# A change to a kernel

A Trainium2 kernel in raw Bass. Each change is traced through the code before it is run; then its result is given, and at the end why.

## The inputs

From the reference program:

~~~python
D_MODEL = 1024
BATCH = 1
SEQ = 256
DEPTH = 2
GRID_W = 64
N_MIXERS = 2
NORM_EPS = 1e-6
ROPE_THETA = 10000.0
RET_HEADS = 4
RET_DK = 256
RET_DV = 512
RET_QK = RET_HEADS * RET_DK
RET_V = RET_HEADS * RET_DV
RET_CHUNK = 128
ATT_HEADS = 8
ATT_KV_HEADS = 2
ATT_HD = 128
ATT_GROUP = ATT_HEADS // ATT_KV_HEADS
ATT_Q = ATT_HEADS * ATT_HD
ATT_KV = ATT_KV_HEADS * ATT_HD
Q_BLOCK = 128
D_FF = 2816
N_EXPERTS = 8
TOP_K = 2
D_FF_EXPERT = 3584
kernel_name = 'hybrid_retention_gqa_moe_adaln_encoder'
_drawn_inputs = setup_inputs
def setup_inputs(seed: int = 0) -> dict:
    key = jax.random.key(seed)
    ks = iter(jax.random.split(key, 40))
    D = D_MODEL
    def nrm(shape, scale):
        return jax.random.normal(next(ks), shape, jnp.float32) * scale
    def gain(n):
        return 1.0 + nrm((n,), 0.02)
    a = 5.0 + jnp.arange(RET_HEADS, dtype=jnp.float32)
    base_logit = jnp.log(2.0 ** a - 1.0)
    inp = {}
    inp['x'] = nrm((BATCH, SEQ, D), 1.0)
    inp['c'] = nrm((BATCH, D), 1.0)
    inp['l0_ada_w'] = nrm((D, 6 * D), 0.5 * D ** -0.5)
    inp['l0_ada_b'] = nrm((6 * D,), 0.01)
    inp['l0_norm1_g'] = gain(D)
    inp['l0_norm2_g'] = gain(D)
    inp['l0_ret_w_in'] = nrm((D, 2 * RET_QK + 2 * RET_V), D ** -0.5)
    inp['l0_ret_decay_logit'] = base_logit[None, :] + nrm((2, RET_HEADS), 0.01)
    inp['l0_ret_gn_g'] = gain(RET_V)
    inp['l0_ret_w_out'] = nrm((RET_V, D), RET_V ** -0.5)
    inp['l0_ffn_w_gate'] = nrm((D, D_FF), D ** -0.5)
    inp['l0_ffn_w_up'] = nrm((D, D_FF), D ** -0.5)
    inp['l0_ffn_w_down'] = nrm((D_FF, D), D_FF ** -0.5)
    inp['l1_ada_w'] = nrm((D, 6 * D), 0.5 * D ** -0.5)
    inp['l1_ada_b'] = nrm((6 * D,), 0.01)
    inp['l1_norm1_g'] = gain(D)
    inp['l1_norm2_g'] = gain(D)
    inp['l1_attn_w_qkv'] = nrm((D, ATT_Q + 2 * ATT_KV), D ** -0.5)
    inp['l1_attn_q_norm_g'] = gain(ATT_HD)
    inp['l1_attn_k_norm_g'] = gain(ATT_HD)
    inp['l1_attn_w_out'] = nrm((ATT_Q, D), ATT_Q ** -0.5)
    inp['l1_moe_w_router'] = nrm((D, N_EXPERTS), D ** -0.5)
    inp['l1_moe_b_router'] = nrm((N_EXPERTS,), 0.01)
    inp['l1_moe_w_gate'] = nrm((N_EXPERTS, D, D_FF_EXPERT), D ** -0.5)
    inp['l1_moe_w_up'] = nrm((N_EXPERTS, D, D_FF_EXPERT), D ** -0.5)
    inp['l1_moe_w_down'] = nrm((N_EXPERTS, D_FF_EXPERT, D), D_FF_EXPERT ** -0.5)
    inp['final_ada_w'] = nrm((D, 2 * D), 0.5 * D ** -0.5)
    inp['final_ada_b'] = nrm((2 * D,), 0.01)
    inp['final_norm_g'] = gain(D)
    return inp
def setup_inputs(seed=0):
    import zlib
    import numpy as np
    out = dict(_drawn_inputs(seed))
    spreads = {}
    factors = {'l0_ada_b': 3.97,
     'l0_norm1_g': 5.802,
     'l0_norm2_g': 5.995,
     'l0_ret_gn_g': 6.686,
     'l1_ada_b': 4.733,
     'l1_norm1_g': 8.0,
     'l1_norm2_g': 18.632,
     'l1_attn_q_norm_g': 8.0,
     'l1_attn_k_norm_g': 8.0,
     'l1_moe_b_router': 29.209,
     'final_ada_b': 4.39,
     'final_norm_g': 7.756}
    for name, (base, spread) in spreads.items():
        noise = np.random.default_rng([zlib.crc32(name.encode()), seed]).standard_normal(out[name].shape)
        drawn = base * np.exp(spread * noise) if base else spread * noise
        out[name] = jnp.asarray(drawn.astype(out[name].dtype))
    for name, factor in factors.items():
        out[name] = (out[name] * factor).astype(out[name].dtype)
    return out
~~~

## The kernel

This version passes the check below. Parts that the changes do not touch are left out, as marked.

~~~python
from contextlib import ExitStack
import numpy as np
import concourse.bass as bass
from concourse import mybir
P = 128
D = 1024
SEQ = 256
TT = SEQ // P
KT = D // P
GRID_W = 64
RH, RDK, RDV = 4, 256, 512
RQK, RV = RH * RDK, RH * RDV
W_IN = 2 * RQK + 2 * RV
AH, AKV, AHD = 8, 2, 128
QKV = (AH + 2 * AKV) * AHD
FF = 2816
E = 8
# ... lines 18 to 30 left out
CB = 512
# ... lines 32 to 44 left out
U_MOE = U_AOUT + 2 * (D // CB)
# ... lines 46 to 49 left out
SLOTS = 128
# ... lines 51 to 62 left out
C_ONE = C_ID + P
# ... lines 64 to 71 left out
def shape_constants():
# ... lines 73 to 77 left out
    tok = np.arange(SEQ)
    pos = [(tok // GRID_W).astype(np.float32), (tok % GRID_W).astype(np.float32)]
# ... lines 80 to 98 left out
def encoder(nc, x, l0_ada_w, l0_ada_b, l0_norm2_g, l0_ret_w_in, l0_ret_decay_logit,
# ... lines 100 to 104 left out
    with ctx:
# ... lines 106 to 158 left out
        hT_hi = at("hT_hi", [KT, SEQ], R, F32R)
        hT_lo = at("hT_lo", [KT, SEQ], R + 8 * KW, F32R)
# ... lines 161 to 205 left out
        hl = at("hl", [TT, D], R + 24 * KW, F32R)
# ... lines 207 to 231 left out
        wr_hl = at("wr_hl", [KT, 2 * E], R + 59 * KW, F32R)
        pos = at("pos", [TT, 2 * E], R + 57 * KW)
        rsm = at("rsm", [TT, 10, 8], R + 53 * KW)
        ridx = at("ridx", [TT, 8], R + 54 * KW, U32)
        rtab = at("rtab", [2 * N_TAB + 8], R + 55 * KW)
        rflag = at("rflag", [4, 8], R + 56 * KW)
        brt = at("brt", [E], R + 61 * KW + 128)
        assert base + 4 * (R + 64 * KW) <= nc.sbuf_usable_end, (base + 4 * (R + 64 * KW), nc.sbuf_usable_end)
        bank = ctx.enter_context(nc.psum_tensor("bank", [P, 8, 512], F32))
# ... lines 241 to 250 left out
        ones = cst[:, C_ONE:C_ONE + P]
# ... lines 252 to 262 left out
        pre_load = [sem(f"pre_load{i}") for i in range(2 * KT)]
# ... lines 264 to 295 left out
        hT_hi_done = sem("hT_hi_done")
# ... lines 297 to 346 left out
        r_mm = sem("r_mm")
# ... lines 348 to 350 left out
        r_rank = sem("r_rank")
        r_meta = sem("r_meta")
        hh_done = sem("hh_done")
        hl_done = sem("hl_done")
# ... lines 355 to 370 left out
        hrow_out = sem("hrow_out")
# ... lines 372 to 415 left out
        def _(sp):
# ... lines 417 to 426 left out
            sp.sem_inc(hT_hi_done, 4)
# ... lines 428 to 440 left out
            def load_ada(c, half, w, bias, col, more=0):
                sp.wait_ge(a_free[half], c + 1 + more)
                sp.dma_start(ada_w[:, half], rows(w)[:, AK * half:AK * half + AK, bass.ds(col, AC)]).then_inc(a_load[half], 16)
                if half == 0:
                    sp.dma_start(ada_b[0:1, :], bias.unsqueeze(0)[:, bass.ds(col, AC)]).then_inc(a_load[half], 16)
            def load_pre(half, k):
                src = rows(l0_ada_w)[:, k, 0:2 * D].rearrange("p (s n) -> p s n", s=2)
                sp.dma_start(pre_w[half][:, k], src[:, :, half * HALF:(half + 1) * HALF]).then_inc(pre_load[half * KT + k], 16)
# ... lines 449 to 451 left out
            sp.dma_start(vecs[:, :, :], columns.rearrange("p (a k) -> p a k", k=KT)).then_inc(c_in, 16)
# ... lines 453 to 555 left out
        def _(pool):
            nc.gpsimd.memset(ada_b[:, :], 0.0).then_inc(b_zero, 1)
            n_link = [0]
            def link(ins):
                n_link[0] += 1
                ins.then_inc(p_link, 1)
                pool.wait_ge(p_link, n_link[0])
# ... lines 563 to 604 left out
            for n, tab in ((1, ktab), (0, qtab)):
                gain = again[:, n, :].rearrange("p (f s i) -> p f s i", f=2, s=2)
                for i, c0 in enumerate((C_AC, C_AS)):
                    for t in range(TT):
                        trig = cst[:, c0 + t * 64:c0 + (t + 1) * 64].rearrange("p (f i) -> p f i", f=2)
                        nc.gpsimd.tensor_tensor(tab[:, i, t, :].rearrange("p (f s i) -> p f s i", f=2, s=2), gain,
                                                trig.unsqueeze(2).to_broadcast([P, 2, 2, 32]), ALU.mult).then_inc(tab_done, 1)
# ... lines 612 to 618 left out
            pool.wait_ge(r_mm, 1)
# ... lines 620 to 624 left out
            pool.wait_ge(hrow_out, 32)
# ... lines 626 to 631 left out
            with pool.Fori(1, passes) as w:
# ... lines 633 to 644 left out
                nc.gpsimd.tensor_scalar(snext[:, 0:1], snext[:, 0:1], float(NOWHERE), None, ALU.add).then_inc(snext_done, 1)
# ... lines 646 to 659 left out
            for t in range(TT):
# ... lines 661 to 667 left out
                nc.gpsimd.tensor_tensor(moe[:, t, :], moe[:, t, :], ysec[t][:, :], ALU.add).then_inc(y_sum, 1)
        @block.scalar
        def _(act):
            n_link = [0]
            def link(ins):
                n_link[0] += 1
                ins.then_inc(s_link, 1)
                act.wait_ge(s_link, n_link[0])
# ... lines 676 to 700 left out
            def high_T(s, tiles=(0, 1)):
                for i in range(2 * tiles[0], 2 * tiles[-1] + 2):
                    act.wait_ge(tr_done, 4 * s + i + 1)
                    t, g = i // 2, i % 2
                    nc.scalar.copy(hT_hi[:, 4 * g:4 * g + 4, t * P:(t + 1) * P],
                                   bank[:, 4 + i, :].rearrange("p (k n) -> p k n", k=4)).then_inc(hT_hi_done, 1)
# ... lines 707 to 784 left out
            def g_roots(h):
                act.wait_ge(mv_done, h + 1)
                i = slice(2 * h, 2 * h + 2)
# ... lines 788 to 825 left out
            nc.scalar.copy(ones_r[:, :], ones)
# ... lines 827 to 835 left out
            def half_square(t, n):
                act.wait_ge(resid, 1 + 2 * t + n)
                cols = slice(n * CB, (n + 1) * CB)
# ... lines 839 to 884 left out
            def head_roots(i):
                act.wait_ge(hsum, i + 1)
                hd = slice(AH, AH + AKV) if i == 0 else slice(4 * i - 4, 4 * i)
# ... lines 888 to 948 left out
            for h in range(AH):
# ... lines 950 to 958 left out
                if h == 4:
                    act.wait_ge(r_in, 32)
                    nc.scalar.copy(wr_hl[:, :, 0:E], wr[:, :, :]).then_inc(r_w, 1)
# ... lines 962 to 965 left out
            def copy_rows(t):
                act.wait_ge(h_ready, 2 * 3 + t + 1)
                act.dma_start(h_dram[t * P:(t + 1) * P, :], hs[:, t, :]).then_inc(hrow_out, 16)
                nc.scalar.copy(hh[:, t, :], hs[:, t, :]).then_inc(hh_done, 1)
            def high_e(b, more=0, occ=0):
                act.wait_ge(w_load[b % RING], 32 * (b // RING + 1) + occ * 32)
                nc.scalar.copy(hi_e(b), stage[:, b % RING, :]).then_inc(hi_done, 1)
            high_e(U_MOE)
            norm(3, (10, 12), (0,))
            copy_rows(0)
            high_T(3, (0,))
            norm(3, (10, 12), (1,))
            high_T(3, (1,))
            copy_rows(1)
            act.wait_ge(w_used, RING + U_AOUT + 4)
            high_e(U_MOE + 1)
            high_e(U_MOE + 2)
# ... lines 983 to 991 stand in the diff
            def take_rows(w):
                act.wait_ge(g_tr, w + 1)
                act.wait_ge(w_used, w * UNITS_ITEM + (RING + U_MOE - 4))
                nc.scalar.copy(hg_hi[:, :, :], bank[:, 6:8, :].rearrange("p b (k n) -> p (b k) n", k=4)).then_inc(hg_hi_done, 1)
            def take_index(w, first=False):
                act.wait_ge(put_tr, w + 1)
                if first:
# ... lines 999 to 1010 left out
            def take_down(n):
                act.wait_ge(dn_w, n + 1)
                cols = slice(n * CB, (n + 1) * CB)
# ... lines 1014 to 1018 left out
            def chunk(b, n, more, occ):
                for k in range(4):
                    high_e(b + k, more, occ)
                e_high_act(n - 1)
                high_e(b + 4, more, occ)
                high_e(b + 5, more, occ)
                e_silu_step(n, more + (RING + b + 2))
            def middle(w, first=2):
# ... lines 1027 to 1032 stand in the diff
            e_silu_step(0, RING + U_MOE + 2)
            for k in range(2, 4):
                high_e(U_MOE + 4 + k)
            e_high_act(0)
            take_index(0, True)
            high_e(U_MOE + 8)
            high_e(U_MOE + 9)
            e_silu_step(1, RING + U_MOE + 6)
# ... lines 1041 to 1045 left out
            with act.Fori(1, passes) as w:
# ... lines 1047 to 1049 left out
                high_e(b, m, o)
                high_e(b + 1, m, o)
                take_rows(w)
                high_e(b + 2, m, o)
                high_e(b + 3, m, o)
                e_high_act(o - 1)
                high_e(b + 4, m, o)
                high_e(b + 5, m, o)
                e_silu_step(o, m + (RING + b + 2))
                b = U_MOE + 4
                for k in range(4):
                    high_e(b + k, m, o)
                take_out(w, m + (RING + U_MOE + 4))
                e_high_act(o)
                high_e(b + 4, m, o)
                high_e(b + 5, m, o)
# ... lines 1066 to 1071 left out
            high_e(U_END - 2, m, o)
            high_e(U_END - 1, m, o)
# ... lines 1074 to 1087 left out
        def _(dve):
            n_link = [0]
            def link(ins):
                n_link[0] += 1
                ins.then_inc(v_link, 1)
                dve.wait_ge(v_link, n_link[0])
# ... lines 1094 to 1101 left out
            def ada(c, half, more=0, split=None):
# ... lines 1103 to 1106 left out
                for j in range(AK):
                    k = AK * half + j
                    ins = nc.vector.scalar_tensor_tensor(out=acc, in0=ada_w[:, half, j, :], scalar=cact[:, k:k + 1],
                                                         in1=acc if k else ada_b[:, :], op0=ALU.mult, op1=ALU.add)
                    if k < KT - 1:
                        ins.then_inc(a_step, 1)
                        dve.wait_ge(a_step, (KT - 1) * c + k + 1 + more * (KT - 1))
# ... lines 1114 to 1116 left out
                    if split is not None and j == 1:
                        ada_low(split, more)
                dve.sem_inc(a_free[half], 1)
            def scale(s, took):
# ... lines 1121 to 1124 left out
                nc.vector.scalar_tensor_tensor(out=m[:, 1, :], in0=m[:, 1, :], scalar=1.0, in1=normg[:, :],
                                               op0=ALU.add, op1=ALU.mult).then_inc(scale_done, 1)
            def norm(s, after=(0, 0)):
# ... lines 1128 to 1136 left out
                for t in range(TT):
# ... lines 1138 to 1141 left out
                    nc.vector.scalar_tensor_tensor(out=hs[:, t, :], in0=hs[:, t, :], scalar=rstd[:, t:t + 1],
                                                   in1=m[:, 0, :], op0=ALU.mult, op1=ALU.add).then_inc(h_ready, 1)
            def low_T(s, tiles=(0, 1)):
                for i in range(2 * tiles[0], 2 * tiles[-1] + 2):
                    dve.wait_ge(hT_hi_done, 4 * s + i + 1)
                    t, g = i // 2, i % 2
                    nc.vector.tensor_tensor(hT_lo[:, 4 * g:4 * g + 4, t * P:(t + 1) * P],
                                            bank[:, 4 + i, :].rearrange("p (k n) -> p k n", k=4),
                                            hT_hi[:, 4 * g:4 * g + 4, t * P:(t + 1) * P].bitcast(F32),
                                            ALU.subtract).then_inc(hT_done, 1)
            def residual(s, order, used):
                m = mods[:, s % 2, 2]
                for (n, t, src), u in zip(order, used):
                    cols = slice(n * CB, (n + 1) * CB)
                    if u is None:
# ... lines 1157 to 1160 left out
                    nc.vector.tensor_tensor(xs[:, t, cols], xs[:, t, cols], hs[:, t, cols], ALU.add).then_inc(resid, 1)
            def pre(half, ks):
                acc = pre_sum(half)
                for k in ks:
                    dve.wait_ge(pre_load[half * KT + k], 16)
                    if k == 0:
                        ins = nc.vector.tensor_scalar(acc, pre_w[half][:, k], cact[:, k:k + 1], None, ALU.mult)
                    else:
                        ins = nc.vector.scalar_tensor_tensor(out=acc, in0=pre_w[half][:, k], scalar=cact[:, k:k + 1],
                                                             in1=acc, op0=ALU.mult, op1=ALU.add)
                    if k < KT - 1:
                        ins.then_inc(p_step, 1)
                        dve.wait_ge(p_step, (KT - 1) * half + k + 1)
                    else:
                        ins.then_inc(p_acc, 1)
            def columns_pre(half):
                b, ks = COL_BANK[half], slice(AK * half, AK * half + AK)
                dve.wait_ge(p_sum, half + 1)
                nc.vector.tensor_tensor(pm[:, 0, ks], bank[:, b, 0:AK], vecs[:, 2, ks], ALU.add)
                link(nc.vector.scalar_tensor_tensor(out=pm[:, 2, ks], in0=bank[:, b, AK:2 * AK], scalar=1.0,
                                                    in1=vecs[:, 3, ks], op0=ALU.add, op1=ALU.add))
                nc.vector.tensor_tensor(pm[:, 1, ks], pm[:, 2, ks], vecs[:, 1, ks], ALU.mult).then_inc(p_col, 1)
                dve.wait_ge(p_col, half + 1)
            def full_pre(half, k):
                dve.wait_ge(xT_out, 4)
                j = AK * half + k
                link(nc.vector.tensor_scalar(yT[:, k, :], (xT0, xT1)[half][:, k, :], pm[:, 1, j:j + 1], pm[:, 0, j:j + 1], ALU.mult, ALU.add))
            def low_pre(half, k):
                j = AK * half + k
                dve.wait_ge(h0_hi, j + 1)
                nc.vector.tensor_tensor(hT_lo[:, j, :], yT[:, k, :], hT_hi[:, j, :].bitcast(F32),
# ... lines 1192 to 1198 left out
            pre(0, range(1, KT))
# ... lines 1200 to 1224 left out
            def decay_arg(h):
                link(nc.vector.tensor_scalar(dec[:, h], dst[:, 0], decln[:, h:h + 1], None, ALU.mult))
                nc.vector.scalar_tensor_tensor(out=dec[:, h], in0=dst[:, 1], scalar=decln[:, RH + h:RH + h + 1],
                                               in1=dec[:, h], op0=ALU.mult, op1=ALU.add).then_inc(arg_done, 1)
# ... lines 1229 to 1245 left out
            def weight(h):
                dve.wait_ge(sc_done, h + 1)
                dve.wait_ge(dec_done, h + 1)
                nc.vector.scalar_tensor_tensor(out=dec[:, h], in0=bank[:, 6, :], scalar=float(RDK) ** -0.5,
# ... lines 1250 to 1317 left out
            def seam_add(t, n):
                cols = slice(n * CB, (n + 1) * CB)
                nc.vector.tensor_tensor(xs[:, t, cols], xs[:, t, cols], hs[:, t, cols], ALU.add).then_inc(resid, 1)
# ... lines 1321 to 1323 left out
            def seam_shift(s, t):
                dve.wait_ge(root_done, 2 * s + t + 1)
                link(nc.vector.reciprocal(rstd[:, t:t + 1], root[:, t:t + 1]))
                for n in range(2):
                    cols = slice(n * CB, (n + 1) * CB)
                    nc.vector.scalar_tensor_tensor(out=hs[:, t, cols], in0=hs[:, t, cols], scalar=rstd[:, t:t + 1],
                                                   in1=mods[:, s % 2, 0, cols], op0=ALU.mult,
                                                   op1=ALU.add).then_inc((h_half, h_ready)[n], 1)
            def out_scale(t, n):
                dve.wait_ge(scale_done, 2)
                dve.wait_ge(resid, 1 + 2 * t + n)
                cols = slice(n * CB, (n + 1) * CB)
# ... lines 1336 to 1356 left out
            def f_low_act(cc, dst=faT_lo, part=faT_hi):
                dve.wait_ge(f_hi, cc + 1)
                nc.vector.tensor_tensor(dst[:, :, :], bank[:, 2, :].rearrange("p (k n) -> p k n", k=2),
                                        part[:, :, :].bitcast(F32), ALU.subtract).then_inc(f_lo, 1)
            def f_units(it, q, between=None):
# ... lines 1362 to 1365 left out
                if between is not None:
# ... lines 1367 to 1414 left out
            def ada_step(c, k):
# ... lines 1416 to 1421 left out
                ins = nc.vector.scalar_tensor_tensor(out=acc, in0=ada_w[:, half, k % AK, :], scalar=cact[:, k:k + 1],
                                                     in1=acc if k else ada_b[:, :], op0=ALU.mult, op1=ALU.add)
                if k < KT - 1:
                    ins.then_inc(a_step, 1)
                    dve.wait_ge(a_step, (KT - 1) * c + k + 1)
# ... lines 1427 to 1431 left out
            def head_sums(i):
                dve.wait_ge(sq_done, TT * (i + 1))
                hd, m = (slice(AH, AH + AKV), AKV) if i == 0 else (slice(4 * i - 4, 4 * i), 4)
                nc.vector.tensor_reduce(ahs[:, :, 0, hd], asq[:, :, 0:m * AHD].rearrange("p t (h d) -> p t h d", h=m), AX.X,
                                        ALU.add).then_inc(hsum, 1)
            def head_rope(first, m, tab, ready):
# ... lines 1438 to 1441 left out
                part = slice(first // 2 % 2 * 2 * AHD, (first // 2 % 2 * 2 + m) * AHD)
                c, sn = apc[:, :, part], aps[:, :, part]
                for z, j in ((c, 0), (sn, 1)):
                    ins = nc.vector.tensor_tensor(z.rearrange("p t (h d) -> p t h d", h=m), xh,
                                                  tab[:, j, :, :].unsqueeze(2).to_broadcast([P, TT, m, AHD]), ALU.mult)
# ... lines 1447 to 1449 left out
                return nc.vector.tensor_tensor(x[:, :, :, 1, :], c[:, :, :, 1, :], sn[:, :, :, 0, :], ALU.add)
            def head_scales(i):
                dve.wait_ge(hroot, i + 1)
                hd = slice(AH, AH + AKV) if i == 0 else slice(4 * i - 4, 4 * i)
                link(nc.vector.reciprocal(ahs[:, :, 2, hd], ahs[:, :, 1, hd]))
                if i:
                    link(nc.vector.tensor_scalar(ahs[:, :, 3, hd], ahs[:, :, 2, hd], float(AHD) ** -0.5, None, ALU.mult))
# ... lines 1457 to 1472 left out
            nc.vector.tensor_tensor(kx, kx, ahs[:, :, 2, AH:AH + AKV].unsqueeze(3).to_broadcast([P, TT, AKV, AHD]),
                                    ALU.mult).then_inc(arope, 1)
            low(U_QKV + 5)
            for k in range(5, KT):
# ... lines 1477 to 1523 left out
            nc.vector.tensor_tensor(wr_hl[:, :, E:2 * E], wr[:, :, :], wr_hl[:, :, 0:E].bitcast(F32), ALU.subtract).then_inc(r_w, 1)
# ... lines 1525 to 1527 left out
            def residual_tile(t):
                m = mods[:, 0, 2]
                for n in range(2):
                    cols = slice(n * CB, (n + 1) * CB)
# ... lines 1532 to 1536 left out
                    nc.vector.tensor_tensor(xs[:, t, cols], xs[:, t, cols], hs[:, t, cols], ALU.add).then_inc(resid, 1)
            def norm_tile(s, t, after):
# ... lines 1539 to 1544 left out
                nc.vector.scalar_tensor_tensor(out=hs[:, t, :], in0=hs[:, t, :], scalar=rstd[:, t:t + 1],
                                               in1=m[:, 0, :], op0=ALU.mult, op1=ALU.add).then_inc(h_ready, 1)
            def rows_low(t):
                dve.wait_ge(hh_done, t + 1)
                nc.vector.tensor_tensor(hl[:, t, :], hs[:, t, :], hh[:, t, :].bitcast(F32), ALU.subtract).then_inc(hl_done, 1)
# ... lines 1550 to 1553 left out
            low_e(U_MOE)
            for t in range(TT):
                residual_tile(t)
                norm_tile(3, t, 10 + 2 * t)
            low_T(3)
            rows_low(0)
            io8 = iota[:, 0:8]
            dve.wait_ge(r_mm, 1)
# ... lines 1562 to 1593 stand in the diff
                return ins
            def low_gathered(w):
                dve.wait_ge(gath, w * 2 + 2)
                nc.vector.tensor_copy(hg_lo[:, :, :], bank[:, 4:6, :].rearrange("p b (k n) -> p (b k) n", k=4)).then_inc(hg_lo_done, 1)
            def e_mul(n, used):
                dve.wait_ge(w_used, used)
                dve.wait_ge(e_silu, n + 1)
                nc.vector.tensor_tensor(eact[:, :], bank[:, 1, :], esil[:, :], ALU.mult).then_inc(e_act, 1)
            def low_rows(w):
                dve.wait_ge(hg_hi_done, w + 1)
                nc.vector.tensor_tensor(hg_lo[:, :, :], bank[:, 6:8, :].rearrange("p b (k n) -> p (b k) n", k=4),
                                        hg_hi[:, :, :].bitcast(F32), ALU.subtract).then_inc(hg_lo_done, 1)
            def e_low_act(n, dst=eaT_lo, part=eaT_hi):
                dve.wait_ge(e_hi, n + 1)
                nc.vector.tensor_tensor(dst[:, :, :], bank[:, 2, :].rearrange("p (k n) -> p k n", k=4),
                                        part[:, :, :].bitcast(F32), ALU.subtract).then_inc(e_lo, 1)
            low_e(U_MOE + 1)
            low_gathered(0)
# ... lines 1612 to 1618 stand in the diff
            link(nc.vector.tensor_copy(rtab[q0, 0:E], cst[q0, C_IOTA:C_IOTA + E]))
            link(nc.vector.tensor_copy(rtab[q0, N_TAB:N_TAB + E], cst[q0, C_IOTA:C_IOTA + E]))
            link(nc.vector.tensor_scalar(rtab[q0, E:N_TAB], rflag[q0, 3, :], -1.0, float(N_TAB), ALU.mult, ALU.add))
            link(nc.vector.tensor_scalar(rtab[q0, E:N_TAB], rtab[q0, E:N_TAB], float(E - 1), None, ALU.min))
            link(nc.vector.tensor_scalar(rtab[q0, N_TAB + E:2 * N_TAB], rtab[q0, E:N_TAB], float(E), None, ALU.add))
            link(nc.vector.tensor_reduce(rtab[q0, 2 * N_TAB + 1:2 * N_TAB + 2], rflag[q0, 0, :], AX.X, ALU.add))
            link(nc.vector.tensor_scalar(rtab[q0, 2 * N_TAB:2 * N_TAB + 1], rtab[q0, 2 * N_TAB + 1:2 * N_TAB + 2], float(E), None, ALU.add))
            nc.vector.tensor_copy(meta[q0, 0:2 * N_TAB + 2], rtab[q0, 0:2 * N_TAB + 2]).then_inc(r_meta, 1)
            def weigh_down(n):
                dve.wait_ge(dn_part, n + 1)
                cols = slice(n * CB, (n + 1) * CB)
                nc.vector.scalar_tensor_tensor(out=dnw[n][:, :], in0=bank[:, 4 + n, :], scalar=ix[:, 30:31],
                                               in1=mods[:, 1, 2, cols], op0=ALU.mult, op1=ALU.mult).then_inc(dn_w, 1)
            def low_down(n):
                dve.wait_ge(dn_hi_done, n + 1)
                cols = slice(n * CB, (n + 1) * CB)
# ... lines 1635 to 1647 left out
            choose(pick_next, slice(1, 2)).then_inc(pick_done, 1)
            for t in range(TT):
                nc.vector.tensor_copy(tokv[:, t, 8:9], cst[:, C_EPS + 1 + t:C_EPS + 2 + t])
                ins = nc.vector.tensor_scalar(tokv[:, t, 0:E], rsm[:, t, 7, :], float(SEQ), cst[:, C_EPS + 3 + t:C_EPS + 4 + t],
                                              ALU.mult, ALU.add)
# ... lines 1653 to 1659 left out
            for t in range(TT):
                r = rsm[:, t]
                link(nc.vector.tensor_scalar(r[:, 5, 1:2], r[:, 5, 0:1], 1.0, None, ALU.add))
# ... lines 1663 to 1665 left out
                link(nc.vector.scalar_tensor_tensor(out=comb[:, t, :], in0=r[:, 6, :], scalar=r[:, 5, 2:3],
                                                    in1=r[:, 9, :], op0=ALU.mult, op1=ALU.add))
# ... lines 1668 to 1671 left out
            for j in range(2, N_EC - 1):
                b, i = U_MOE - 2 + 6 * j, 4 * (j - 2)
                low_e(b)
                ada_step(A_AT + (i) // KT, (i) % KT)
                e_mul(j - 1, RING + b - 2)
                low_e(b + 1)
                ada_step(A_AT + (i + 1) // KT, (i + 1) % KT)
                low_e(b + 2)
                low_e(b + 3)
                ada_step(A_AT + (i + 2) // KT, (i + 2) % KT)
                e_low_act(j - 1)
                low_e(b + 4)
                ada_step(A_AT + (i + 3) // KT, (i + 3) % KT)
# ... lines 1685 to 1729 left out
            for t in range(TT):
# ... lines 1731 to 1733 left out
                link(nc.vector.tensor_tensor(xs[:, t, :], xs[:, t, :], moe[:, t, :], ALU.add))
            dve.wait_ge(put_done, extra + (E + 1))
            def add_down(i):
                n, t = i // 2, i % 2
                cols = slice(n * CB, (n + 1) * CB)
                dve.wait_ge(scat, i + 1)
                nc.vector.tensor_tensor(xs[:, t, cols], xs[:, t, cols], bank[:, (6, 4)[t] + n, :], ALU.add).then_inc(resid, 1)
# ... lines 1741 to 1749 left out
        def _(pe):
            mm = nc.tensor.matmul
            def ada_sum(c, more=0):
                pe.wait_ge(a_acc, c + 1 + more)
                pe.wait_ge(a_out, c + 1 + more)
                mm(bank[:, 3, :], ones, ada_acc[:, c % 2, :], start=True, stop=True).then_inc(a_sum, 1)
            def ada_split_sum(c, more=0):
                pe.wait_ge(a_lo, split_count(c, more))
                pe.wait_ge(a_out, c + 1 + more)
                mm(bank[:, 3, :], ones_r[:, :], high_sum(c, more), start=True, stop=False)
                mm(bank[:, 3, :], ones_r[:, :], ada_lo[:, c % 2, :], start=False, stop=True).then_inc(a_sum, 1)
            def keep_busy(n, b):
                for _ in range(n):
                    mm(bank[:, b, 0:P], ones, ident, start=True, stop=True)
            def turn(s, tiles=(0, 1), halves=None):
                for i in range(2 * tiles[0], 2 * tiles[-1] + 2):
                    t, g = i // 2, i % 2
                    if halves is not None and g == 0:
                        pe.wait_ge(h_half, halves + t + 1)
                    else:
                        pe.wait_ge(h_ready, 2 * s + t + 1)
                    for k in range(4):
                        kt = 4 * g + k
                        ins = nc.tensor.transpose(bank[:, 4 + i, k * P:(k + 1) * P], hs[:, t, kt * P:(kt + 1) * P], ident)
                    ins.then_inc(tr_done, 1)
            def three(dst_ap, a_hi, a_lo, w_hi, w_lo, first, last):
                mm(dst_ap, a_hi, w_hi, start=first, stop=False)
                mm(dst_ap, a_hi, w_lo, start=False, stop=False)
                return mm(dst_ap, a_lo, w_hi, start=False, stop=last)
# ... lines 1779 to 1783 left out
            def product(b, more, nk, k0, lhs_hi, lhs_lo, dsts, first, last, hT_from=None, tell=False, each=None, between=None):
                h, l = unit(b, nk, more)
                for t, dst_ap in enumerate(dsts):
                    if t and between is not None:
                        between()
                    if hT_from is not None:
                        pe.wait_ge(hT_done, 4 * hT_from + 2 * t + k0 // 4 + 1)
                    for k in range(nk):
                        if t == 0 and each is not None:
                            pe.wait_ge(each, k0 + k + 1)
                        tok = slice(t * P, (t + 1) * P)
                        ins = three(dst_ap, lhs_hi[:, k0 + k, tok], lhs_lo[:, k0 + k, tok], h[:, k, :], l[:, k, :],
# ... lines 1796 to 1800 left out
            def sum_pre(half):
                pe.wait_ge(p_acc, half + 1)
                for j in range(2 * AK):
                    ins = mm(bank[:, COL_BANK[half], j:j + 1], pre_sum(half)[:, j // AK, (j % AK) * P:(j % AK + 1) * P],
                             ones[:, 0:1], start=True, stop=True)
                ins.then_inc(p_sum, 1)
            def turn_x():
                for t in range(TT):
                    pe.wait_ge(xr_done, t + 1)
                    for k in range(KT):
# ... lines 1811 to 1832 left out
            keep_busy(8, 0)
            turn_x()
            keep_busy(24, 0)
            sum_pre(0)
            keep_busy(8, 0)
            for u in range(2 * N_IN):
# ... lines 1839 to 1841 left out
                product(U_RET + u, 0, 4, 4 * kg, hT_hi, hT_lo, [bank[:, PAIRS[cc % 3][t], :] for t in range(TT)],
# ... lines 1843 to 1848 left out
            def scores(h):
# ... lines 1850 to 1853 left out
                for jt in range(TT):
                    for k in range(2):
                        ins = mm(bank[:, 6, jt * SEQ:(jt + 1) * SEQ], rqk[h][:, 1, k, jt * P:(jt + 1) * P],
                                 rqk[h][:, 0, k, :], start=(k == 0), stop=(k == 1))
                ins.then_inc(sc_done, 1)
            def values(h):
# ... lines 1860 to 1863 left out
                for t in range(TT):
                    for jt in range(TT):
                        ins = mm(bank[:, (7, 2)[t], :], dec[:, h, jt * SEQ + t * P:jt * SEQ + (t + 1) * P],
# ... lines 1867 to 1876 left out
            def out_half(i, t):
# ... lines 1878 to 1880 left out
                tok = slice(t * P, (t + 1) * P)
                for k in range(4):
                    ins = three(bank[:, OUT[n][t], :], yT_hi[:, 4 * kg + k, tok], yT_lo[:, 4 * kg + k, tok], h[:, k, :], l[:, k, :],
# ... lines 1884 to 1925 left out
            def f_gate_up(b, more, cc, hT_from=None):
                pe.wait_ge(f_act, cc)
                for j in range(2):
                    product(b + j, more, 4, 4 * j, hT_hi, hT_lo, [bank[:, t, :] for t in range(TT)], j == 0, j == 1, hT_from)
# ... lines 1930 to 1936 left out
            def f_down(b, more, cc, first, last, lhs=(faT_hi, faT_lo), between=None):
                pe.wait_ge(f_lo, cc + 1)
                h, l = unit(b, 2, more)
                for t in range(TT):
                    if t and between is not None:
                        between()
                    for n in range(2):
                        for k in range(2):
                            tok, cols = slice(t * P, (t + 1) * P), slice(n * CB, (n + 1) * CB)
                            ins = three(bank[:, 4 + 2 * t + n, :], lhs[0][:, k, tok], lhs[1][:, k, tok],
# ... lines 1947 to 1950 left out
            turn(1, (0,), 0)
            for t in range(TT):
                for j in range(2):
                    h, l = unit(U_FF + j, 4)
                    pe.wait_ge(hT_done, 4 * 1 + 2 * t + j + 1)
                    tok = slice(t * P, (t + 1) * P)
                    for k in range(4):
                        if t == 0 and j == 1 and k == 3:
                            turn(1, (1,), 0)
                        ins = three(bank[:, t, :], hT_hi[:, 4 * j + k, tok], hT_lo[:, 4 * j + k, tok], h[:, k, :], l[:, k, :],
# ... lines 1961 to 1982 left out
            def qkv_unit(k):
                i, kg = k // 2, k % 2
                product(U_QKV + k, 0, 4, 4 * kg, hT_hi, hT_lo, [bank[:, QKV_BANK[i][t], :] for t in range(TT)],
                        kg == 0, kg == 1)
            def qkv_half(k, t, between=None):
                i, kg = k // 2, k % 2
                h, l = unit(U_QKV + k, 4)
                tok = slice(t * P, (t + 1) * P)
                for j in range(4):
                    if j == 3 and between is not None:
                        between()
                    ins = three(bank[:, QKV_BANK[i][t], :], hT_hi[:, 4 * kg + j, tok], hT_lo[:, 4 * kg + j, tok],
# ... lines 1995 to 2005 left out
            def a_scores(h):
                if h >= 2:
                    pe.wait_ge(at_exp, 2 * h - 2)
                for t in range(TT):
                    ins = mm(bank[:, 4 + h % 2, t * SEQ:(t + 1) * SEQ], aqT[:, h, t * P:(t + 1) * P],
# ... lines 2011 to 2021 left out
            def a_values(h):
# ... lines 2023 to 2026 left out
                for k in range(TT):
                    ins = mm(bank[:, O_BANK[h], 0:SEQ], qkv[:, k, vo:vo + AHD], probT[:, h % 2, k, :],
                             start=(k == 0), stop=(k == TT - 1))
                ins.then_inc(at_o, 1)
            def ao_unit(k, t):
# ... lines 2032 to 2035 left out
                tok = slice(t * P, (t + 1) * P)
                for j in range(4):
                    ins = three(bank[:, 2 * n + t, :], oT_hi[:, 4 * kg + j, tok], oT_lo[:, 4 * kg + j, tok],
# ... lines 2039 to 2043 left out
            turn(2, (0,), 2)
            for t in range(TT):
                for k in range(2):
                    pe.wait_ge(hT_done, 4 * 2 + 2 * t + k + 1)
                    qkv_half(k, t, (lambda: turn(2, (1,), 2)) if t == 0 and k == 1 else None)
# ... lines 2049 to 2080 left out
                    ao_unit(0, 1)
                    pe.wait_ge(aq_out, 5)
                if h == 7:
                    ao_unit(1, 0)
            a_values(AH - 1)
            ao_unit(1, 1)
            pe.wait_ge(o_lo, AH)
            for t in range(TT):
# ... lines 2089 to 2115 stand in the diff
                                     pick[:, t, :], start=(t == 0), stop=(t == TT - 1))
                    ins.then_inc(gath, 1)
            def unit_e(b, nk, more):
                pe.wait_ge(lo_done, b + 1 + more)
                h = hi_e(b).rearrange("p (k n) -> p k n", k=nk)
                l = lo[:, b % RING, :].rearrange("p (k n) -> p k n", k=nk)
                return h, l
            def index_rows(w):
                pe.wait_ge(pick_done, w + 2)
                for t in range(TT):
                    ins = mm(bank[:, 3, 0:9], pick_next[:, t, :].bitcast(F32), tokv[:, t, 0:9], start=(t == 0), stop=(t == TT - 1))
                ins.then_inc(put_tr, 1)
            def turn_pick(ready):
# ... lines 2129 to 2131 left out
                for t in range(TT):
                    ins = mm(bank[:, 3, SEQ:SEQ + 1], pick[:, t, :].bitcast(F32), tokv[:, t, 9:10], start=(t == 0), stop=(t == TT - 1))
                ins.then_inc(put_tr, 1)
            def turn_rows(w):
                pe.wait_ge(grow_in, w * 16)
                for k in range(KT):
# ... lines 2138 to 2144 left out
            def e_down_step(b, more, n, first, last, hi_a=eaT_hi, lo_a=eaT_lo, between=None):
                pe.wait_ge(e_lo, n + 1)
                for g in range(2):
                    h, l = unit_e(b + g, 2, more)
                    for c2 in range(2):
                        for k in range(2):
                            cols = slice(c2 * CB, (c2 + 1) * CB)
# ... lines 2152 to 2154 left out
                    if g == 0 and between is not None:
                        e_turn(between)
            def e_down_last(b, more, n):
                pe.wait_ge(e_lo, n + 1)
                parts = [unit_e(b + g, 2, more) for g in range(2)]
                for c2 in range(2):
                    cols = slice(c2 * CB, (c2 + 1) * CB)
# ... lines 2162 to 2166 left out
            def scatter():
                pe.wait_ge(put_done, extra + (E + 1))
                for n in range(2):
                    pe.wait_ge(dn_done, n + 1)
                    cols = slice(n * CB, (n + 1) * CB)
                    for t in range(TT):
                        mm(bank[:, (6, 4)[t] + n, :], put[:, t * P:(t + 1) * P], dn_hi[:, cols], start=True, stop=False)
                        mm(bank[:, (6, 4)[t] + n, :], put[:, t * P:(t + 1) * P], dn_lo[:, cols], start=False, stop=True).then_inc(scat, 1)
# ... lines 2175 to 2181 left out
            def first_half():
                h, l = unit_e(U_MOE, 4, 0)
                for k in range(4):
                    mm(bank[:, 0, :], hg_hi[:, k, :], h[:, k, :], start=(k == 0), stop=False)
                    mm(bank[:, 0, :], hg_hi[:, k, :], l[:, k, :], start=False, stop=False)
                pe.wait_ge(hg_lo_done, 1)
                for k in range(4):
                    ins = mm(bank[:, 0, :], hg_lo[:, k, :], h[:, k, :], start=False, stop=False)
# ... lines 2190 to 2194 left out
            def e_gate_up(b, more, n):
                pe.wait_ge(e_act, n)
                e_half(b, 0, more)
                e_half(b, 1, more)
            def chunk(b, n, more):
                e_gate_up(b, more, n)
                e_down_step(b + 4, more, n - 1, False, False)
                e_turn(n)
# ... lines 2203 to 2210 stand in the diff
            e_half(U_MOE, 1, 0)
            pe.wait_ge(tokv_done, 1)
            for t in range(TT):
                mm(bank[:, 3, 16:24], pick[:, t, :].bitcast(F32), tokv[:, t, 0:E], start=(t == 0), stop=(t == TT - 1))
            index_rows(0)
            e_turn(0)
            e_gate_up(U_MOE + 4, 0, 1)
            e_down_step(U_MOE + 8, 0, 0, True, False)
# ... lines 2219 to 2279 left out
~~~

## The check

Each version is built for the chip and then run in the instruction-level simulator with its race detector on. The run must end, and the outputs must be finite and agree with the reference within bounds. A version can fail by a data race, a semaphore race, a deadlock, NaN or inf, wrong values, a read of memory that it has not written, or a refusal by the build. The simulator fills memory that was never written with NaN and refuses most reads of bytes that still belong to an earlier tile.

## Change 1, to the kernel above

~~~diff
--- before.py
+++ after.py
@@ -983,9 +983,6 @@
             act.wait_ge(r_d, 1)
             nc.scalar.activation(rsm[:, :, 5, 0:1], rsm[:, :, 4, 0:1], ACT.Exp).then_inc(r_e, 1)
             high_e(U_MOE + 3)
-            act.wait_ge(hl_done, 2)
-            act.wait_ge(hrow_out, 32)
-            high_e(U_MOE + 4)
             def take_gathered(w):
                 act.wait_ge(gath, w * 2 + 1)
                 nc.scalar.copy(hg_hi[:, :, :], bank[:, 6:8, :].rearrange("p b (k n) -> p (b k) n", k=4)).then_inc(hg_hi_done, 1)
@@ -1027,6 +1024,9 @@
                 with act.Fori(first, N_EC - 1) as j:
                     chunk(U_MOE + 4, w * N_EC + j, w * UNITS_ITEM + j * 6 - 6, w * N_EC + j - 1)
             take_gathered(0)
+            act.wait_ge(hl_done, 2)
+            act.wait_ge(hrow_out, 32)
+            high_e(U_MOE + 4)
             act.wait_ge(hg_hi_done, 1)
             act.wait_ge(gath, 2)
             high_e(U_MOE + 5)
@@ -1562,32 +1562,32 @@
             both = rsm[:, :, 0, :]
             link(nc.vector.tensor_tensor(both, bank[:, 0:2, 0:E], brt[:, :].unsqueeze(1).to_broadcast([P, TT, E]), ALU.add))
             link(nc.vector.tensor_tensor(both, bank[:, 0:2, E:2 * E], both, ALU.add))
-            for step in range(4):
+            for step in range(2):
                 for t in range(TT):
                     r = rsm[:, t]
                     if step == 0:
                         ins = nc.vector.max(r[:, 1, :], r[:, 0, :])
                     if step == 1:
                         ins = nc.vector.max_index(ridx[:, t, :], r[:, 1, :], r[:, 0, :])
-                    if step == 2:
-                        ins = nc.vector.tensor_copy(r[:, 2, :], ridx[:, t, :])
-                    if step == 3:
-                        nc.vector.tensor_scalar(r[:, 6, :], io8, r[:, 2, 0:1], None, ALU.is_equal)
-                        ins = nc.vector.tensor_scalar(r[:, 7, :], io8, r[:, 2, 1:2], None, ALU.is_equal)
                 link(ins)
+            link(nc.vector.tensor_copy(rsm[:, :, 2, :], ridx[:, :, :]))
+            for i in range(2):
+                ins = nc.vector.tensor_tensor(rsm[:, :, 6 + i, :], io8.unsqueeze(1).to_broadcast([P, TT, 8]),
+                                              rsm[:, :, 2, i:i + 1].to_broadcast([P, TT, 8]), ALU.is_equal)
+            link(ins)
             nc.vector.tensor_tensor(rsm[:, :, 8, :], rsm[:, :, 6, :], rsm[:, :, 7, :], ALU.add).then_inc(r_sel, 1)
             nc.vector.tensor_tensor(rsm[:, :, 4, 0:1], rsm[:, :, 1, 1:2], rsm[:, :, 1, 0:1], ALU.subtract).then_inc(r_d, 1)
-            rows_low(1)
             dve.wait_ge(r_rank, 1)
             dve.wait_ge(r_sel, 1)
             ranks = bank[:, 2, 0:16].rearrange("p (t e) -> p t e", t=TT)
             link(nc.vector.scalar_tensor_tensor(out=rsm[:, :, 3, :], in0=ranks, scalar=1000.0,
                                                 in1=rsm[:, :, 8, :], op0=ALU.add, op1=ALU.mult))
             link(nc.vector.tensor_scalar(pos[:, :, 0:E], rsm[:, :, 3, :], -1000.0, None, ALU.add))
-            nc.vector.tensor_scalar(pos[:, :, E:2 * E], rsm[:, :, 3, :], -1000.0 - SLOTS, None, ALU.add)
             for t in range(TT):
                 ins = nc.vector.tensor_scalar(pick[:, t, :], iota, pos[:, t, 0:1], None, ALU.is_equal)
             ins.then_inc(pick_done, 1)
+            rows_low(1)
+            nc.vector.tensor_scalar(pos[:, :, E:2 * E], rsm[:, :, 3, :], -1000.0 - SLOTS, None, ALU.add)
             def choose(tile, col):
                 for t in range(TT):
                     ins = nc.vector.tensor_scalar(tile[:, t, :], iota, pos[:, t, col], None, ALU.is_equal)
@@ -1612,7 +1612,8 @@
             low_e(U_MOE + 2)
             low_e(U_MOE + 3)
             q0 = slice(0, 1)
-            link(nc.vector.tensor_scalar(rflag[q0, 0, :], bank[q0, 2, 16:24], float(SLOTS), None, ALU.is_gt))
+            dve.wait_ge(r_rank, 2)
+            link(nc.vector.tensor_scalar(rflag[q0, 0, :], bank[q0, 3, 24:32], float(SLOTS), None, ALU.is_gt))
             link(nc.vector.tensor_scalar(rflag[q0, 1, :], cst[q0, C_IOTA:C_IOTA + 8], -1.0, float(N_TAB), ALU.mult, ALU.add))
             link(nc.vector.tensor_tensor(rflag[q0, 2, :], rflag[q0, 0, :], rflag[q0, 1, :], ALU.mult))
             link(nc.vector.max(rflag[q0, 3, :], rflag[q0, 2, :]))
@@ -2089,27 +2090,36 @@
                 ao_unit(2, t)
                 ao_unit(3, t)
             pe.wait_ge(r_w, 2)
-            for t in range(TT):
-                turn(3, (t,))
-                if t == 0:
-                    keep_busy(16, 2)
-            for t in range(TT):
+            def route_high(t):
+                pe.wait_ge(hT_hi_done, 4 * 3 + 2 * t + 2)
+                for k in range(KT):
+                    mm(bank[:, t, 0:2 * E], hT_hi[:, k, t * P:(t + 1) * P], wr_hl[:, k, :], start=(k == 0), stop=False)
+            def route_low(t):
                 pe.wait_ge(hT_done, 4 * 3 + 2 * t + 2)
-                tok = slice(t * P, (t + 1) * P)
                 for k in range(KT):
-                    mm(bank[:, t, 0:2 * E], hT_hi[:, k, tok], wr_hl[:, k, :], start=(k == 0), stop=False)
-                    ins = mm(bank[:, t, 0:2 * E], hT_lo[:, k, tok], wr_hl[:, k, :], start=False, stop=(k == KT - 1))
-            ins.then_inc(r_mm, 1)
-            keep_busy(6, 5)
+                    ins = mm(bank[:, t, 0:2 * E], hT_lo[:, k, t * P:(t + 1) * P], wr_hl[:, k, :], start=False, stop=(k == KT - 1))
+                return ins
+            turn(3, (0,))
+            keep_busy(4, 2)
+            route_high(0)
+            keep_busy(9, 2)
+            turn(3, (1,))
+            route_low(0)
+            route_high(1)
+            route_low(1).then_inc(r_mm, 1)
+            keep_busy(9, 5)
             pe.wait_ge(r_sel, 1)
             mm(bank[:, 2, 0:8], tri, rsm[:, 0, 8, :], start=True, stop=True)
             mm(bank[:, 2, 8:16], tri, rsm[:, 1, 8, :], start=True, stop=False)
-            mm(bank[:, 2, 8:16], ones, rsm[:, 0, 8, :], start=False, stop=True)
-            mm(bank[:, 2, 16:24], ones, rsm[:, 0, 8, :], start=True, stop=False)
-            mm(bank[:, 2, 16:24], ones, rsm[:, 1, 8, :], start=False, stop=True).then_inc(r_rank, 1)
+            mm(bank[:, 2, 8:16], ones, rsm[:, 0, 8, :], start=False, stop=True).then_inc(r_rank, 1)
+            mm(bank[:, 3, 24:32], ones, rsm[:, 0, 8, :], start=True, stop=False)
+            mm(bank[:, 3, 24:32], ones, rsm[:, 1, 8, :], start=False, stop=True).then_inc(r_rank, 1)
             def gather(w):
                 pe.wait_ge(pick_done, w + 1)
+                pe.wait_ge(hh_done, 2)
                 for part, b0 in ((hh, 6), (hl, 4)):
+                    if part is hl:
+                        pe.wait_ge(hl_done, 2)
                     for k in range(KT):
                         for t in range(TT):
                             ins = mm(bank[:, b0 + k // 4, (k % 4) * P:(k % 4 + 1) * P], part[:, t, k * P:(k + 1) * P],
@@ -2203,8 +2213,7 @@
             def middle(w):
                 with pe.Fori(2, N_EC - 1) as j:
                     chunk(U_MOE + 4, w * N_EC + j, w * UNITS_ITEM + j * 6 - 6)
-            pe.wait_ge(hl_done, 2)
-            keep_busy(2, 5)
+            keep_busy(4, 5)
             gather(0)
             pe.wait_ge(hg_hi_done, 1)
             first_half()
~~~

### Trace

1. Hunks in order.
 - Activation queue: `high_e(U_MOE + 4)` and its waits `hl_done >= 2`, `hrow_out >= 32` move from before to after `take_gathered(0)`. Touches `hi_e`, `hg_hi`, banks 6 and 7.
 - DVE routing: copy and compare steps become three instructions over both tiles (`ridx`, `rsm` rows 2, 6, 7). `rows_low(1)` and the write of `pos[:, :, E:2*E]` move behind `pick_done`.
 - DVE flags: a new wait `r_rank >= 2`; the count is read from bank 3, columns 24:32.
 - PE routing: `route_high` and `route_low` are split (banks 0, 1); `keep_busy` counts change (banks 2, 5); the rank sums signal twice, the counts going to bank 3.
 - PE gather: waits on `hh_done` and `hl_done` move inside; the outer `hl_done` wait goes.

2. Router counts. `route_high(0)` waits `hT_hi_done >= 14`, `route_high(1)` 16. For s=3 the writer sequence is 4 by `sp.sem_inc(hT_hi_done, 4)`, 8 for s=1 and 2, then one per copy: 13, 14, 15, 16. At 14 the two copies of tile 0 (g=0, 1) are done, so all eight k rows of columns 0:128 exist; at 16 those of tile 1. DVE's `low_T` already relies on the same thresholds. ACT's remaining `hT_hi` copies write only columns 128:256, and they wait for the turn of tile 1, which PE issues behind `route_high(0)`. `r_w >= 2` still precedes both and covers `wr_hl`.

3. Does the new order close a cycle? PE: turn tile 0 (`h_ready` 7), `route_high(0)` (ACT's `high_T(3, (0,))`), turn tile 1 (`h_ready` 8), `route_low(0)` (`hT_done` 14), `route_high(1)`, `route_low(1)` (`hT_done` 16). ACT runs `norm` on tile 0, `copy_rows(0)`, `high_T` on tile 0, then `norm` on tile 1. None of these needs `route_high(0)` to have run. DVE does both norm tiles before `low_T(3)`, so 14 comes after `h_ready` 8; PE asks for 14 only after the turn of tile 1, whose transposes ACT then needs. No cycle.

4. Banks in that stretch. `ao_unit` left its sums in `bank[:, 2 * n + t]`: tile 0 in banks 0 and 2, tile 1 in 1 and 3. `turn(3, (0,))` waits for h_ready of tile 0, after `residual_tile(0)`, before `keep_busy(4, 2)` and `route_high(0)` touch banks 2 and 0. Bank 1 is opened by `route_high(1)`, after `turn(3, (1,))` has waited for tile 1. The second turn writes banks 6 and 7, while DVE and ACT can only be in 4 and 5 until `tr_done` says more.
 Accumulation: bank 0 starts at k=0 in `route_high(0)`, and the bursts between go to bank 2, the transposes to 6 and 7; no `start=True` lands in bank 0 before `route_low(0)` adds to it. The Trainium skill's PSUM page says such a start clears the bits of the whole bank on its quadrants, so this matters and holds. Bank 1 runs without interruption. `keep_busy(9, 5)` follows the `hT_done` 16 wait, so DVE is done with bank 5.

5. DVE compares. `link(nc.vector.tensor_copy(rsm[:, :, 2, :], ridx[:, :, :]))` has [P, 2, 8] on both sides, u32 to fp32, as the old per-tile copies did. The compare reads `io8.unsqueeze(1).to_broadcast([P, TT, 8])` and `rsm[:, :, 2, i:i + 1].to_broadcast([P, TT, 8])`: the second has size 1 in its last dim, so index i of each tile is repeated over eight experts. i=0 gives row 6, i=1 row 7, the values formerly written by `r[:, 2, 0:1]` and `r[:, 2, 1:2]`. All operands start at partition 0, so no quadrant difference arises. Three-dim broadcasts of this kind are used in the `both` add. Row 2 is linked before the compares; `link(ins)` on the second compare precedes the add, and DVE is strict FIFO by the tensor engine page, so the first compare is done too.

6. Rank signal. The first `r_rank` increment is on the last matmul of columns 8:16 of bank 2, and DVE's `ranks` reads 0:16 only. The same page states matmuls complete in program order, so columns 0:8 are in as well. The count matmuls then write bank 3 while DVE reads bank 2: different banks. Could `r_rank >= 1` be met by the wrong increment? Both come from PE in order, so 1 means the first. The later wait for 2 precedes the read of `bank[q0, 3, 24:32]`.

7. Is bank 3 free on both sides? Before: its `ao_unit` sum for tile 1 is consumed before `h_ready` 8, waited in the second turn. After: PE's next visible bank 3 writer is `mm(bank[:, 3, 16:24], ...)`, behind `pe.wait_ge(tokv_done, 1)`. The `tokv` rows are made by DVE after the rflag read and its link, so the write cannot meet the read. `gather(0)` uses 4 to 7 and `first_half` bank 0; the body of `e_half` is left out, though its partner code reads bank 1. The count group itself is start then accumulate, nothing between.

8. Moved `pos` write. `pick` reads `pos[:, t, 0:1]`, from the linked first half. The second half is now written after `rows_low(1)`, without a link of its own. Its readers go through `choose`; the first visible is `choose(pick_next, slice(1, 2))`, after the many linked rflag and rtab instructions. A later link on the FIFO DVE queue covers it.

9. Gather. `pick_done >= 1`, then `hh_done >= 2` covers both `hh` tiles; the hl part waits `hl_done >= 2`. ACT issues `copy_rows(1)` before `high_e(U_MOE + 1)`, so hh arrives; `rows_low(1)` is ahead of `low_gathered(0)` on DVE, so hl arrives without needing gath. Banks 6 and 7 were freed by `hT_done` 16, and 4 and 5 likewise. The `hh_done` and `hl_done` counts do not depend on `w`.

10. ACT move. Can `take_gathered(0)` starve? It waits `gath >= 1`, which depends on pick and hh, not on unit U_MOE+4. PE's work up to the first `gath` increment needs no high part of U_MOE+4. So no cycle. The `hl_done` and `hrow_out` waits travelled with `high_e(U_MOE + 4)`, so if that slot covers `hs` the rows are still read first.

11. One effect remains: `hg_hi` can now be written while `rows_low(1)` still reads `hs[:, 1]` and writes `hl`, and while the row DMAs read `hs`. Does `hg_hi` overlap those? Its address line is left out. The old waits stood directly ahead of `high_e(U_MOE + 4)`, which points to that slot as their purpose; no printed line puts `hg_hi` on `hs` or `hl`. PE reads `hl` only in the second part, after `hl_done` 2. The matching question for Pool cannot be settled from the printed lines, though its `hrow_out` wait is unchanged.

12. Weighing: router split, bank 3 and compares all close. The riskiest new access is the bank 3 count read, closed by `dve.wait_ge(r_rank, 2)` before it and `pe.wait_ge(tokv_done, 1)` after it. The unseen placement of `hg_hi` is the remaining doubt, a race if it overlaps. The forecast is a pass.

Verdict before the run: it passes the check (chance of passing: 80 in 100).

### Result

The version passed the check.

## Why change 1 passed

A near version failed with a data race:

~~~text
RaceCondition: Single-core race (core 0)
READ(hh_126) without proper synchronization with prior op WRITE(hh_126) which is Activation instruction #306, but this READ is only synchronized with Activation instructions through #304.
Prior Instruction I-1902 : ACT TensorCopy out=[dt.float32r@hh_126_set+1024:[[2048, 128], [1, 1024]]] in=[dt.float32@hs_62_set+1024:[[2048, 128], [1, 1024]]]  update:S[hh_done]++1
[cut]
~~~

From that version to this one:

~~~diff
--- before.py
+++ after.py
@@ -2117,4 +2117,5 @@
             def gather(w):
                 pe.wait_ge(pick_done, w + 1)
+                pe.wait_ge(hh_done, 2)
                 for part, b0 in ((hh, 6), (hl, 4)):
                     if part is hl:
~~~

The weak point is the read of `hh` by `gather(0)` on PE. `gather` multiplies both tiles, `part[:, t, ...]`, and ACT writes them in `copy_rows(t)`, signalling `hh_done`. Before the change `pe.wait_ge(hl_done, 2)` stood ahead of `gather(0)`. That covered `hh` too, because `rows_low(t)` waits for `hh_done` at t + 1 before it raises `hl_done`; `rows_low(1)` also preceded the `pick` writes.

The change lets `pick_done` come before `rows_low(1)` and delays the `hl_done` wait to the `hl` part. So `pick_done` no longer implies that tile 1 of `hh` is written. On PE, `hT_done` 16 implies the ACT copies of `high_T(3, (1,))`, but `copy_rows(1)` comes after those.

The near version lacks only `pe.wait_ge(hh_done, 2)`. Its message names the `hh_126` write at offset 1024, which is tile 1, as Activation #306, with the reader ordered only through #304. The message does not print the reader. The one added line is a PE wait inside `gather`, directly ahead of its `hh` part, and the printed DVE reader `rows_low` has its own `hh_done` wait, so the reader is the `hh` part of `gather(0)`. #304 is likely the last `hT_hi` copy, with the row DMA between. With the wait, both copies have completed before the first `hh` matmul. The deciding rule, that a cross-engine read needs a wait that covers its producer's write, directly or through another engine, is what the message reports.

On a chip. No chip run of this version is shown, and a pass in the simulator leaves that open.

The trace in hindsight. The forecast was right. Step 9 decided it: it reads "`hh_done >= 2` covers both `hh` tiles", and `hl_done >= 2` as the wait of the `hl` part. It did not trace that moving `rows_low(1)` behind `pick_done` made the wait necessary, and step 12 ranked the bank 3 count read as riskier.

Two statements are false, though neither changes the forecast. Step 1 says that the wait on `hh_done` moves inside `gather`; the diff adds it, and PE had no printed `hh_done` wait there before. Step 8 names `choose(pick_next, slice(1, 2))` as the first visible reader of the moved half of `pos`; that call reads column 1, which lies in `pos[:, :, 0:E]`, so no reader of `pos[:, :, E:2 * E]` is printed. Step 11 left the address of `hg_hi` open, and inferred the purpose of the moved waits; the pass settles in the simulator that no flagged overlap follows. Step 7 rested on the left-out body of `e_half`, and step 8 on readers in left-out lines; no race was reported in either.

To carry over. When a wait is moved later, or a producer is moved behind the signal a consumer uses, list every buffer that wait covered indirectly and make sure that a wait still covers each, directly or through another engine, before its first read, as `hh` here was covered only indirectly, through `hl_done` and through `pick_done` while `rows_low(1)` stood before it.
